# Layer with forgetting attention, S5 scan, memory attention and gated merge

A Trainium2 kernel in Tile, and a series of changes to it. Each change is traced through the code, then its result is given.

The kernel computes one layer over 2048 tokens of width 1024. `proj` normalises the tokens in chunks of 512, transposes them on TensorE and multiplies them by streamed weight tiles; operands are split into high and low parts, so `mm3` issues three matmuls per block of 128. ScalarE and VectorE take the sums out of PSUM, and DMAs store them in DRAM buffers such as `s["mkh"]`, which later phases load. The S5, GLU and memory branches are Python generators advanced beside the projections, and the forgetting attention is advanced beside the gate projections and the first part of the merge. PSUM tags A, B, C and F share eight banks; dependencies follow from tile accesses, and a slot returns once every accessor of its tile has finished.

## The inputs

The reference program's inputs, by name, type and shape:

~~~text
x: float32 [1, 2048, 1024]
mem: float32 [1, 256, 1024]
g_norm: float32 [1, 1024]
g_mem_norm: float32 [1, 1024]
g_final: float32 [1024]
w_in: float32 [1, 1024, 8716]
b_forget: float32 [1, 12]
b_merge: float32 [1, 3072]
w_mem_kv: float32 [1, 1024, 1024]
lam_re: float32 [1, 48, 64]
lam_im: float32 [1, 48, 64]
log_step: float32 [1, 48]
s5_b_re: float32 [1, 48, 64, 16]
s5_b_im: float32 [1, 48, 64, 16]
s5_c_re: float32 [1, 48, 16, 64]
s5_c_im: float32 [1, 48, 16, 64]
s5_d: float32 [1, 768]
w_glu: float32 [1, 768, 768]
b_glu: float32 [1, 768]
w_proj_fox: float32 [1, 768, 1024]
w_proj_s5: float32 [1, 768, 1024]
w_proj_mem: float32 [1, 512, 1024]
w_out: float32 [1, 1024, 1024]
~~~

## The kernel

This version passes the check below. Parts that the changes do not touch are left out, as marked.

~~~python
import concourse.bass as bass
import concourse.tile as tile
from concourse import mybir
F32 = mybir.dt.float32
F32R = mybir.dt.float32r
BF16 = mybir.dt.bfloat16
AF = mybir.ActivationFunctionType
ALU = mybir.AluOpType
AX = mybir.AxisListType
PSUM = bass.MemoryType.PSUM
D = 1024
L = 2048
NC = 4
CW = 512
KD = 8
ML = 256
DF = 768
H = 12
DH = 64
DM = 512
HM = 4
EPS = 1e-6
NEG = -1e30
TILES = [(n, i) for n, k in (("u", 6), ("v", 4), ("gs", 6), ("qm", 4), ("gm", 4), ("q", 6), ("k", 6), ("gf", 6), ("gl", 24))
         for i in range(k)]
NV = 268
COL0 = {"q": 0, "k": 768, "v": 1536, "fl": 2304, "gf": 2316, "u": 3084, "gs": 3852,
        "qm": 4620, "gm": 5132, "gl": 5644}
RATE = [1.7, 2.0, 4.0]
PB = 6
PN = 768
WARM = 40
GB = 5
PACE, LAG = 0.35, 10
PSB = {"A": 2, "B": 3, "C": 2, "F": 1}
PS2 = {"A": 3, "B": 3, "C": 1, "F": 1}
def fl32(ap):
    return ap.bitcast(F32)
class Layer:
    def __init__(self, tc, ins, out):
        self.tc, self.nc, self.i, self.out = tc, tc.nc, ins, out
        self.nfa = 0
    def pool(self, name, bufs=1, space=None, side=None):
        kw = dict(name=name, bufs=bufs)
        if space is not None:
            kw["space"] = space
        if side is not None:
            kw["side"] = side
        cm = self.tc.tile_pool(**kw)
        p = cm.__enter__()
        return p, (lambda: cm.__exit__(None, None, None))
    def dram(self, name, shape, dt=F32):
        return self.tc.dram_tile(shape, dt, name=name)
    def setup(self):
        nc, i = self.nc, self.i
        self.const, self.close_const = self.pool("const", side="right")
        self.wp, self.close_wp = self.pool("wp", side="right")
        self.ps, self.close_ps = self.pool("ps", space=PSUM)
        c = self.const
        self.eps = c.tile([128, 1], F32, name="eps")
        nc.vector.memset(self.eps, EPS)
        warm = c.tile([128, 1], F32, name="warm")
        nc.scalar.activation(warm, self.eps, AF.Sqrt)
        self.ident = c.tile([128, 128], F32, name="ident")
        nc.scalar.dma_start(out=self.ident, in_=i["ident"])
        self.g1 = c.tile([128, KD], F32, name="g1")
        nc.scalar.dma_start(out=self.g1, in_=i["g_norm"])
        self.identb = c.tile([128, 128], BF16, name="identb")
        nc.vector.tensor_copy(self.identb, self.ident)
        pw = self.psC()
        for n in range(WARM):
            nc.tensor.matmul(pw[:, :128], self.identb, self.identb, start=True, stop=True)
        s = {}
        for n, sh, dt in (
            ("qh", [DF, L], F32), ("ql", [DF, L], F32), ("kh", [DF, L], F32), ("kl", [DF, L], F32),
            ("vs", [H, 16, 128, 128], F32), ("gf", [DF, L], F32), ("gs", [DF, L], F32),
            ("gl", [3 * D, L], F32), ("gm", [DM, L], F32), ("qmh", [DM, L], F32), ("qml", [DM, L], F32),
            ("u", [6, 8, 128, 256], F32), ("kd", [48, 16, 128], F32), ("nf", [H, L], F32), ("yx", [DF, L], F32), ("yc", [6, 8, 128, 256], F32),
            ("ys", [DF, L], F32), ("ym", [DM, L], F32),
            ("mkh", [128, HM, ML], F32), ("mkl", [128, HM, ML], F32),
            ("mvh", [128, 2, DM], F32), ("mvl", [128, 2, DM], F32),
        ):
            s[n] = self.dram("s_" + n, sh, dt)
        self.s = s
    def constants(self):
        nc, i, c = self.nc, self.i, self.const
        mk = c.tile([128, 128], F32, name="mk")
        nc.sync.dma_start(out=mk, in_=i["mask"])
        self.maskb = c.tile([128, 128], BF16, name="maskb")
        nc.vector.tensor_copy(self.maskb, mk)
        self.gmn = c.tile([128, KD], F32, name="gmn")
        nc.sync.dma_start(out=self.gmn, in_=i["g_mem_norm"])
        self.bm = c.tile([128, 24], F32, name="bm")
        nc.sync.dma_start(out=self.bm, in_=i["b_merge"])
        self.bf = c.tile([H, 1], F32, name="bf")
        nc.sync.dma_start(out=self.bf, in_=i["b_forget"])
        self.bg = c.tile([128, 6], F32, name="bg")
        nc.sync.dma_start(out=self.bg, in_=i["b_glu"])
        for t in (self.bm, self.bg):
            nc.vector.tensor_scalar(out=t, in0=t, scalar1=0.5, scalar2=None, op0=ALU.mult)
    def psum(self, tag):
        return self.ps.tile([128, 512], F32, tag=tag, name="ps" + tag, bufs=self.banks[tag])
    def psA(self):
        return self.psum("A")
    def psB(self):
        return self.psum("B")
    def psC(self):
        return self.psum("C")
    def psF(self):
        return self.psum("F")
    def psFA(self):
        self.nfa = 1 - self.nfa
        return self.psum("AF"[self.nfa])
    def load_w(self, src, shape, pool=None, bufs=2):
        raw = self.wp.tile([128, 4 * NV], F32, tag="wraw", name="wraw", bufs=2)
        k, m = shape
        n = k * m
        self.nc.sync.dma_start(out=raw[:, :n], in_=src)
        hi, lo = ((pool or self.wp).tile([128, n if bufs == 1 else 1024], F32R, tag=t, name=t, bufs=bufs) for t in ("whi", "wlo"))
        self.split(hi[:, :n], lo[:, :n], raw[:, :n])
        return (hi[:, :n].rearrange("p (k m) -> p k m", k=k), lo[:, :n].rearrange("p (k m) -> p k m", k=k))
    def mm3(self, out, a, b, first, last):
        nc = self.nc
        nc.tensor.matmul(out, a[0], b[0], start=first, stop=False)
        nc.tensor.matmul(out, a[0], b[1], start=False, stop=False)
        nc.tensor.matmul(out, a[1], b[0], start=False, stop=last)
    def rsqrt(self, p, out, ssq, n):
        nc = self.nc
        v = p.tile([128, n], F32, tag="nv", name="nv", bufs=2)
        t = p.tile([128, n], F32, tag="nt", name="nt", bufs=2)
        nc.vector.tensor_scalar(out=v, in0=ssq, scalar1=1.0 / D, scalar2=EPS, op0=ALU.mult, op1=ALU.add)
        nc.scalar.activation(t, v, AF.Sqrt)
        nc.vector.reciprocal(out, t)
        nc.vector.tensor_mul(t, out, out)
        nc.vector.tensor_mul(t, t, v)
        nc.vector.tensor_scalar(out=t, in0=t, scalar1=-0.5, scalar2=1.5, op0=ALU.mult, op1=ALU.add)
        nc.vector.tensor_mul(out, out, t)
    def norm_T(self, src, nt, g, hi, lo, p, xb, split=False):
        nc = self.nc
        ssq = p.tile([128, 4], F32, tag="ssq", name="ssq", bufs=2)
        rst = p.tile([128, 4], F32, tag="rst", name="rst", bufs=2)
        xs = []
        for t in range(nt):
            x = p.tile([128, D], F32, tag="x", name="x", bufs=xb)
            nc.sync.dma_start(out=x, in_=src[t * 128:(t + 1) * 128, :])
            j = p.tile([128, D], F32, tag="junk", name="junk", bufs=1)
            nc.scalar.activation(j, x, AF.Square, accum_out=ssq[:, t:t + 1])
            xs.append(x)
        self.rsqrt(p, rst[:, :nt], ssq[:, :nt], nt)
        for t in range(nt):
            if t % 2 and split:
                nc.scalar.activation(xs[t], xs[t], AF.Copy, scale=rst[:, t:t + 1])
            else:
                nc.vector.tensor_scalar(out=xs[t], in0=xs[t], scalar1=rst[:, t:t + 1], scalar2=None, op0=ALU.mult)
        for k in range(KD):
            ps = self.psB()
            for t in range(nt):
                nc.tensor.transpose(ps[:, t * 128:(t + 1) * 128], xs[t][:, k * 128:(k + 1) * 128], self.ident)
            w = nt * 128
            nc.scalar.activation(hi[:, k, :], ps[:, :w], AF.Copy, scale=g[:, k:k + 1])
            nc.vector.scalar_tensor_tensor(out=lo[:, k, :], in0=ps[:, :w], scalar=g[:, k:k + 1],
                                           in1=fl32(hi[:, k, :]), op0=ALU.mult, op1=ALU.subtract)
    def open_h(self):
        hB, self.close_hB = self.pool("hB", side="left")
        self.ev, self.close_ev = self.pool("ev", side="left")
        hA, self.close_hA = self.pool("hA", side="left")
        self.hT = [tuple((hA, hB)[c // 2].tile([128, KD, CW], F32R, name=f"h{n}{c}") for n in "hl") for c in range(NC)]
    def norm_x(self, p, c, h=None):
        hi, lo = self.hT[c]
        a, n = (0, CW) if h is None else (h * 256, 256)
        src = self.i["x"][c * CW + a:c * CW + a + n, :]
        self.norm_T(src, n // 128, self.g1, hi[:, :, a:a + n], lo[:, :, a:a + n], p, 7, h == 0)
    def evt(self, tag, dt):
        return self.ev.tile([128, CW], dt, tag=tag, name=tag, bufs=2)
    def proj_mm(self, ps, w, c, a=0, n=CW):
        hh, hl = self.hT[c]
        ts = slice(a, a + n)
        for k in range(KD):
            self.mm3(ps[:, ts], (w[0][:, k, :], w[1][:, k, :]), (hh[:, k, ts], hl[:, k, ts]), k == 0, k == KD - 1)
    def proj_chunk(self, kind, j, w, c, ps=None):
        nc, s = self.nc, self.s
        if ps is None:
            ps = self.psF() if c >= 2 and kind == "gl" else self.psFA()
            self.proj_mm(ps, w, c)
        r = slice(j * 128, (j + 1) * 128)
        cs = slice(c * CW, (c + 1) * CW)
        if kind in ("q", "k", "qm"):
            sc = 0.125 if kind == "q" else 1.0
            hi = self.evt("ehi", F32R)
            lo = self.evt("elo", F32R)
            nc.scalar.activation(hi, ps, AF.Copy, scale=sc)
            if kind == "q":
                nc.vector.scalar_tensor_tensor(out=lo, in0=ps, scalar=sc, in1=fl32(hi), op0=ALU.mult, op1=ALU.subtract)
            else:
                nc.vector.tensor_sub(lo, ps, fl32(hi))
            nc.sync.dma_start(out=s[kind + "h"][r, cs], in_=fl32(hi))
            nc.sync.dma_start(out=s[kind + "l"][r, cs], in_=fl32(lo))
        elif kind in ("gf", "gs", "gm"):
            o = self.evt("ehi", F32)
            nc.scalar.activation(o, ps, AF.Tanh, scale=0.5)
            nc.vector.scalar_tensor_tensor(out=o, in0=o, scalar=1.0, in1=ps, op0=ALU.add, op1=ALU.mult)
            nc.sync.dma_start(out=s[kind][r, cs], in_=o)
        elif kind == "gl":
            o = self.evt("ehi", F32)
            nc.scalar.activation(o, ps, AF.Tanh, bias=self.bm[:, j:j + 1], scale=0.5)
            nc.sync.dma_start(out=s[kind][r, cs], in_=o)
        elif kind == "u":
            o = self.evt("ehi", F32).rearrange("p (t c) -> p t c", t=8)
            nc.vector.tensor_copy(o, ps.rearrange("p (c t) -> p t c", t=8))
            nc.sync.dma_start(out=s["u"][j].rearrange("t p c -> p t c")[:, :, c * 64:(c + 1) * 64], in_=o)
    def w_tile(self, n, pool=None, bufs=2):
        kind = TILES[n][0]
        return self.load_w(self.i["w_in"][n], (4, 256) if kind == "v" else (8, 128), pool, bufs)
    def load_v(self, src, n, p):
        raw = self.wp.tile([128, 4 * NV], F32, tag="wraw", name="wraw", bufs=2)
        self.nc.sync.dma_start(out=raw[:, :4 * n], in_=src)
        w = [p.tile([128, 4 * NV], F32R, tag=t, name=t, bufs=3)[:, :4 * n] for t in ("vhi", "vlo")]
        self.split(w[0], w[1], raw[:, :4 * n])
        return tuple(x.rearrange("p (k m) -> p k m", k=4) for x in w)
    def proj_v(self, g, p):
        nc, s = self.nc, self.s
        n = NV if g == 0 else 256
        src = self.i["w_v0"] if g == 0 else self.i["w_in"][4 + 2 * g:]
        wa = self.load_v(src[0], n, p) if g == 0 else self.w_tile(4 + 2 * g)
        wb = self.load_v(src[1], n, p)
        for t in range(16):
            hh, hl = self.hT[t // 4]
            ts = slice((t % 4) * 128, (t % 4 + 1) * 128)
            ps = self.psFA()
            for k in range(KD):
                w = (wa, wb)[k // 4]
                self.mm3(ps[:, :n], (hh[:, k, ts], hl[:, k, ts]), (w[0][:, k % 4, :], w[1][:, k % 4, :]),
                         k == 0, k == KD - 1)
            o = self.ev.tile([128, 4, 128], F32R, tag="ehi", name="ev_v", bufs=2)
            pv = ps[:, :256].rearrange("p (h d) -> p h d", h=4)
# ... lines 236 to 238 left out
            if g == 0:
                if t % 4 == 0:
                    zt = p.tile([128, 4, H], F32, tag="zt", name="zt", bufs=2)
                nc.scalar.copy(zt[:, t % 4, :], ps[:, 256:NV])
                if t % 4 == 3:
                    pz = self.psB()
                    for a in range(4):
                        nc.tensor.transpose(pz[0:H, a * 128:(a + 1) * 128], zt[:, a, :], self.ident)
                    c = t // 4
                    nc.vector.tensor_scalar(out=self.fz[:, c * CW:(c + 1) * CW], in0=pz[0:H, :], scalar1=self.bf,
                                            scalar2=None, op0=ALU.add)
    def forget(self, p):
        nc, z = self.nc, self.fz
        e = p.tile([H, L], F32, name="fe")
        nc.vector.scalar_tensor_tensor(out=e, in0=z, scalar=-1.0, in1=z, op0=ALU.mult, op1=ALU.max)
        nc.scalar.activation(e, e, AF.Exp, scale=-1.0)
        nc.scalar.activation(e, e, AF.Ln, bias=1.0)
        nc.vector.scalar_tensor_tensor(out=z, in0=z, scalar=0.0, in1=e, op0=ALU.min, op1=ALU.subtract)
        one = p.tile([H, 1], F32, name="fo")
        nc.vector.memset(one, 1.0)
        nc.vector.tensor_tensor_scan(e, one.to_broadcast([H, L]), z, 0.0, ALU.mult, ALU.subtract)
        nc.sync.dma_start(out=self.s["nf"], in_=e)
    def proj_kv(self, p):
        nc, s = self.nc, self.s
        mh = p.tile([128, KD, ML], F32R, name="mh")
        ml = p.tile([128, KD, ML], F32R, name="ml")
        self.norm_T(self.i["mem"], 2, self.gmn, mh, ml, p, 2)
        for j in range(HM):
            w = self.load_w(self.i["w_kv"][j], (8, 128))
            ps = self.psB()
            for k in range(KD):
                self.mm3(ps[:, :ML], (w[0][:, k, :], w[1][:, k, :]), (mh[:, k, :], ml[:, k, :]), k == 0, k == KD - 1)
            o = self.ev.tile([128, 2, ML], F32R, tag="ehi", name="ev_k", bufs=2)
            nc.scalar.copy(o[:, 0, :], ps[:, :ML])
            nc.vector.tensor_sub(o[:, 1, :], ps[:, :ML], fl32(o[:, 0, :]))
            nc.sync.dma_start(out=s["mkh"][:, j, :], in_=fl32(o[:, 0, :]))
            nc.sync.dma_start(out=s["mkl"][:, j, :], in_=fl32(o[:, 1, :]))
            yield
        pst = [self.psC() for _ in range(2)]
        for q in range(4):
            w = self.load_w(self.i["w_kv"][HM + q], (2, 512))
            for t in range(2):
                for k in range(2):
                    kk = q * 2 + k
                    ts = slice(t * 128, (t + 1) * 128)
                    self.mm3(pst[t], (mh[:, kk, ts], ml[:, kk, ts]), (w[0][:, k, :], w[1][:, k, :]), kk == 0, kk == KD - 1)
            yield
        for t in range(2):
            hi = self.evt("ehi", F32R)
            lo = self.evt("elo", F32R)
            nc.scalar.copy(hi, pst[t])
            nc.vector.tensor_sub(lo, pst[t], fl32(hi))
            nc.sync.dma_start(out=s["mvh"][:, t, :], in_=fl32(hi))
            nc.sync.dma_start(out=s["mvl"][:, t, :], in_=fl32(lo))
    def proj(self):
        p, close = self.pool("x", side="right")
        self.norm_x(p, 0, 0)
        self.constants()
        ws = [self.w_tile(0), self.w_tile(1), self.w_tile(2, p, 1)]
        pss = [self.psA(), self.psA(), self.psF()]
        npc = 0
        for h in range(2):
            if h:
                self.norm_x(p, 0, 1)
            for n in range(3):
                self.proj_mm(pss[n], ws[n], 0, h * 256, 256)
        for c in range(NC):
            if c:
                self.norm_x(p, c)
            for n in range(3):
                if c:
                    pss[n], npc = self.psum("CCAAF"[npc % 5]), npc + 1
                    self.proj_mm(pss[n], ws[n], c)
                self.proj_chunk(*TILES[n], ws[n], c, pss[n])
        close()
        def tiles(a, b):
            for n in range(a, b):
                w = self.w_tile(n)
                for c in range(2 if TILES[n][0] == "gl" else NC):
                    self.proj_chunk(*TILES[n], w, c)
                    yield
        p, close = self.pool("x2", side="right")
        kv = self.proj_kv(p)
        for a, b in ((3, 6), (10, 11)):
            for n, _ in enumerate(tiles(a, b)):
                if n % 2 == 0:
                    next(kv, None)
        for _ in kv:
            pass
        close()
        p, close = self.pool("x3", side="right")
        self.fz = p.tile([H, L], F32, name="fz")
        for g in range(3):
            self.proj_v(g, p)
            if g == 0:
                self.forget(p)
        close()
        def side():
            for gen, rate in ((self.gen_s5(), RATE[0]), (self.gen_glu(), RATE[1]), (self.gen_mem(), RATE[2])):
                for _ in gen:
                    yield 1.0 / rate
            self.open_fox()
            yield 1e9
        side = side()
        due = 0.0
        for _ in tiles(11, len(TILES)):
            due += 1.0
            while due > 0.0:
                due -= next(side, 1e9)
        for _ in side:
            pass
    def gen_gl(self):
        for n in range(len(TILES) - 24, len(TILES)):
            w = self.w_tile(n)
            for c in (2, 3):
                ps = self.psF()
                hh, hl = self.hT[c]
                for k in range(KD):
                    self.mm3(ps, (w[0][:, k, :], w[1][:, k, :]), (hh[:, k, :], hl[:, k, :]), k == 0, k == KD - 1)
                    if k % 2 and k < KD - 1:
                        yield
                self.proj_chunk(*TILES[n], w, c, ps)
                yield
    def s5_exp(self, p, out, x):
        v = self.nc.vector
        n, r, a = (p.tile([128, 24], F32, tag=f"e{q}", name=f"e{q}") for q in range(3))
        b = p.tile([128, 24], mybir.dt.int32, tag="e3", name="e3")
# ... lines 366 to 376 left out
    def s5_reduce(self, t, n):
        v = self.nc.vector
        v.tensor_scalar(out=n, in0=t, scalar1=0.15915494309189535, scalar2=12582912.0, op0=ALU.mult, op1=ALU.add)
        v.tensor_scalar(out=n, in0=n, scalar1=-12582912.0, scalar2=None, op0=ALU.add)
        for c in (6.28125, 2029.0 / 1048576.0, 3.0199159819e-7):
            v.scalar_tensor_tensor(out=t, in0=n, scalar=-c, in1=t, op0=ALU.mult, op1=ALU.add)
# ... lines 383 to 399 left out
    def cmul(self, outr, outi, ar, ai, br, bi, t):
        v = self.nc.vector
        v.tensor_mul(outr, ar, br)
        v.tensor_mul(t, ai, bi)
        v.tensor_sub(outr, outr, t)
        v.tensor_mul(outi, ar, bi)
        v.tensor_mul(t, ai, br)
        v.tensor_add(outi, outi, t)
    def s5_prep(self, q, p):
        nc, v, i = self.nc, self.nc.vector, self.i
        N = 24
        t24 = lambda pool, n: pool.tile([128, N], F32, tag=n, name=n)
# ... lines 412 to 424 left out
        ang = p.tile([128, 9, N], F32, name="ang")
        an = p.tile([128, 9, N], F32, name="an")
        sn = self.wi = q.tile([128, 9, N], F32, name="sn")
        cs = self.wr = q.tile([128, 9, N], F32, name="cs")
# ... lines 429 to 433 left out
        pr = self.pr = q.tile([128, 9, N], F32, name="pr")
        pi = self.pi = q.tile([128, 9, N], F32, name="pi")
# ... lines 436 to 443 left out
        self.prr = q.tile([128, 8, N], F32, name="prr")
        self.pir = q.tile([128, 8, N], F32, name="pir")
# ... lines 446 to 462 left out
        br, bi, tb = (q.tile([128, 512], F32, tag=n, name="b" + n)[:, :N * 16].rearrange("p (n h) -> p n h", h=16)
# ... lines 464 to 466 left out
        self.bbr, self.bbi, self.cr, self.ci = (q.tile([128, N, 16], F32, name=n) for n in ("bbr", "bbi", "cr", "ci"))
# ... lines 468 to 471 left out
        self.dd = q.tile([16, 48, 16], F32, name="dd")
        nc.sync.dma_start(out=self.dd, in_=i["s5_d"].rearrange("o (g h) -> o g h", h=16).partition_broadcast(16))
        v.tensor_mul(self.dd, self.dd, self.ident[0:16, 0:16].unsqueeze(1).to_broadcast([16, 48, 16]))
        self.m3 = [q.tile([128, 2, 128], F32, name=f"m3{a}") for a in range(2)]
        for a in range(2):
            nc.vector.memset(self.m3[a], 0.0)
    def s5_pair(self, q, a):
        nc, v, s = self.nc, self.nc.vector, self.s
        sh = [128, 8, 16]
        t = lambda n, w, bufs=1: q.tile([128, w], F32, tag=n, name=n, bufs=bufs)
        u = q.tile([128, 2, 256], F32, tag="u", name="u", bufs=1)
# ... lines 483 to 495 left out
        z = q.tile([128, 2, 144], F32, tag="z", name="z", bufs=1)
        bb = q.tile([128, 2, 16], F32, tag="bb", name="bb", bufs=1)
# ... lines 498 to 513 left out
        kd = q.tile([16, 2, 128], F32, tag="kd", name="kd", bufs=1)
# ... lines 515 to 549 left out
        hs = q.tile([128, 2, 256], F32, tag="hs", name="hs", bufs=1)
# ... lines 551 to 567 left out
        y = q.tile([128, 2, 256], F32, tag="y", name="y", bufs=1)
# ... lines 569 to 571 left out
    def gen_s5(self):
        q, close = self.pool("s5", side="right")
        p, closep = self.pool("s5p", side="right")
        self.s5_prep(q, p)
        closep()
        yield
        for a in range(24):
            yield from self.s5_pair(q, a)
        close()
    def mem_scores(self, p, hd, j, b, P):
# ... lines 582 to 588 left out
        nm, den, rd = (p.tile([128, 1], F32, tag=n, name=n, bufs=2) for n in ("mnm", "mden", "mrd"))
        nc.vector.reduce_max(nm, o, axis=AX.X, negate=True)
        nc.gpsimd.tensor_scalar(out=nm, in0=nm, scalar1=sc, scalar2=1.0, op0=ALU.mult, op1=ALU.mult)
        pr = p.tile([128, ML], F32, tag="mP", name="mP", bufs=4)
# ... lines 593 to 596 left out
    def mem_pv(self, p, hd, j, G, P):
# ... lines 598 to 600 left out
        for kt in range(2):
# ... lines 602 to 604 left out
            hi = p.tile([128, 512], F32R, tag="mhi", name="mhi", bufs=1)
            lo = p.tile([128, 512], F32R, tag="mlo", name="mlo", bufs=1)
# ... lines 607 to 615 left out
    def gen_mem(self):
        nc, s = self.nc, self.s
        p, close = self.pool("mem", side="right")
        self.mk = [p.tile([128, HM, ML], F32R, name=f"mk{a}") for a in range(2)]
        self.mv = [p.tile([128, 2, DM], F32R, name=f"mv{a}") for a in range(2)]
        for t, n in zip(self.mk + self.mv, ("mkh", "mkl", "mvh", "mvl")):
            nc.sync.dma_start(out=fl32(t), in_=s[n])
        for j in range(HM):
            for G in range(4):
                r, cs = slice(j * 128, (j + 1) * 128), slice(G * 512, (G + 1) * 512)
                hd = [p.tile([128, 512], F32R if n != "gm" else F32, tag="m" + n, name="m" + n, bufs=2)
# ... lines 627 to 629 left out
                P = []
# ... lines 631 to 635 left out
    def open_fox(self):
        self.fp, self.close_fp = self.pool("foxh", side="right")
        self.k0, self.q0 = self.fox_keys(0, 0), self.fox_q(0, 0)
    def fox_keys(self, h, c):
        nc, s, p = self.nc, self.s, self.fp
        r, ks = slice(h * DH, (h + 1) * DH), slice(c * 1024, (c + 1) * 1024)
        kk = p.tile([128, 1024], F32R, tag="kk", name="kk", bufs=3)
        v = p.tile([128, 8, 128], F32R, tag="v", name="v", bufs=3)
        nf = p.tile([128, 1024], F32, tag="nf", name="nf", bufs=3)
        nc.sync.dma_start(out=fl32(kk[0:64]), in_=s["kh"][r, ks])
        nc.sync.dma_start(out=fl32(kk[64:128]), in_=s["kl"][r, ks])
        nc.sync.dma_start(out=nf, in_=s["nf"][h:h + 1, ks].partition_broadcast(128))
        nc.sync.dma_start(out=fl32(v), in_=s["vs"][h, c * 8:(c + 1) * 8].rearrange("t p d -> p t d"))
        return kk, v, nf
    def fox_q(self, h, c):
        nc, s, p = self.nc, self.s, self.fp
        r, cs = slice(h * DH, (h + 1) * DH), slice(c * 512, (c + 1) * 512)
        q = []
        for n in ("qh", "ql"):
            t = p.tile([128, 512], F32R, tag=n, name=n, bufs=2)
            for a in range(2):
                nc.sync.dma_start(out=fl32(t[a * 64:(a + 1) * 64]), in_=s[n][r, cs])
            q.append(t)
        return q
    def fox_scores(self, p, hd, q, G, P):
        nc = self.nc
        for b in range(2):
# ... lines 663 to 665 left out
            pr = p.tile([128, L], F32, tag="P", name="P", bufs=self.pb)
            nch = (nk + 511) // 512
            mx = p.tile([128, 4], F32, tag="mx", name="mx", bufs=4)
# ... lines 669 to 682 left out
            nm, den, rd = (p.tile([128, 1], F32, tag=n, name=n, bufs=4) for n in ("nm", "den", "rd"))
# ... lines 684 to 691 left out
    def fox_pv(self, p, h, hd, G, P):
# ... lines 693 to 696 left out
        gf = p.tile([64, 256], F32, tag="gf", name="gf", bufs=2)
        nc.sync.dma_start(out=gf, in_=s["gf"][r, cs])
        for kp in range(G + 1):
            ps = self.psB()
            t = p.tile([128, 2, 512], F32R, tag="Pt", name="Pt", bufs=3)
# ... lines 702 to 725 left out
        t = p.tile([128, 256], F32, tag="ot", name="ot", bufs=1)
        nc.scalar.copy(t, po[:, 256:512])
        nc.vector.tensor_add(t, po[:, 0:256], t)
        o = p.tile([64, 256], F32, tag="oo", name="oo", bufs=2)
# ... lines 730 to 733 left out
    def gen_fox(self):
        p, self.close_f = self.pool("fox", side="right")
        prev = None
        nxt = self.k0
        hd, q = [], None
        for h in range(H):
            hd = [nxt]
            for G in range(8):
                if G % 2 == 0:
                    q = self.fox_q(h, G // 2) if h or G else self.q0
                if G == 2:
                    hd.append(self.fox_keys(h, 1))
                if G == 5 and h + 1 < H:
                    nxt = self.fox_keys(h + 1, 0)
                P = []
                sc = self.fox_scores(p, hd, q, G, P)
                pv = self.fox_pv(p, *prev) if prev else iter(())
                n = prev[2] + 1 if prev else 0
                for b, _ in enumerate(sc):
                    yield
                    for _ in range(n * b // 2, n * (b + 1) // 2):
                        next(pv)
                        yield
                for _ in pv:
                    pass
                prev = (h, hd, G, P)
        for _ in self.fox_pv(p, *prev):
            yield
    def gen_glu(self):
        nc, s = self.nc, self.s
        p, close = self.pool("glu", side="right")
        t = lambda n, dt=F32, bufs=2: p.tile([128, CW], dt, tag=n, name=n, bufs=bufs)
# ... lines 766 to 799 left out
        close()
    def split(self, hi, lo, x, sc=1.0):
        self.nc.gpsimd.tensor_scalar(out=hi, in0=x, scalar1=sc, scalar2=1.0, op0=ALU.mult, op1=ALU.mult)
        if sc == 1.0:
            self.nc.vector.tensor_sub(lo, x, fl32(hi))
        else:
            self.nc.vector.scalar_tensor_tensor(out=lo, in0=x, scalar=sc, in1=fl32(hi), op0=ALU.mult, op1=ALU.subtract)
    SRC = [("ys", k, 1) for k in range(6)] + [("ym", k, 2) for k in range(4)] + [("yx", k, 0) for k in range(6)]
    def ytile(self, dt=F32R):
        i, self.ny = self.ny, self.ny + 1
        p, n = (self.yp, 12) if i % 22 < 12 and i < 80 else (self.yq, 10)
        return p.tile([128, 1024], dt, tag="y", name="ymg", bufs=n)
    def merge_load(self, c, part):
        for n, k, _ in part:
            raw = self.yp.tile([128, CW], F32, tag="yr", name="yr", bufs=2)
            (self.nc.scalar if c else self.nc.sync).dma_start(out=raw, in_=self.s[n][k * 128:(k + 1) * 128, c * CW:(c + 1) * CW])
            y = self.ytile()
            self.split(y[:, :CW], y[:, CW:], raw)
            self.ys.append((y[:, :CW], y[:, CW:]))
    def merge_gate(self, p, br, m, c, bufs=GB):
        t = p.tile([128, CW], F32, tag="g", name="g", bufs=bufs)
        self.nc.sync.dma_start(out=t, in_=self.s["gl"][br * D + m * 128:br * D + (m + 1) * 128, c * CW:(c + 1) * CW])
        return t
    def merge_w(self, m, part, pool=None):
        return [self.load_w(self.i["w_proj"][2 * m + a], (5, 128), pool) for a in range(2)] if part == 0 else \
            [self.load_w(self.i["w_proj_x"][m], (6, 128), pool, 1 if pool else 2)]
    def gen_merge0(self):
# ... lines 827 to 829 left out
        self.mg = [self.yp.tile([128, KD, CW], F32, name="mg0")]
# ... lines 831 to 845 left out
    def merge_out(self):
        nc, s, i = self.nc, self.s, self.i
        p, close = self.pool("mrg", side="right")
        self.yq = p
        self.merge_load(0, self.SRC[10:])
        gfin = p.tile([128, D], F32, name="gfin")
# ... lines 852 to 854 left out
        for c in range(NC):
            if c:
                self.merge_load(c, self.SRC[len(self.ys):])
                mg.append(p.tile([128, KD, CW], F32, name=f"mg{c}"))
            ys, self.ys = self.ys, []
            m_c = mg[c]
            for m in range(KD):
                pss = {0: self.psA(), 1: self.psB(), 2: self.psC()} if c else {0: self.psA()}
                ws = (self.merge_w(m, 0) if c else [None, None]) + self.merge_w(m, 1, p if c else None)
                cnt = {0: 6, 1: 6, 2: 4}
                for kk, (n, k, br) in enumerate(self.SRC):
                    if br in pss:
                        w, q = ws[min(kk // 5, 2)], kk - 5 * min(kk // 5, 2)
                        self.mm3(pss[br], (w[0][:, q, :], w[1][:, q, :]), ys[kk], k == 0, k == cnt[br] - 1)
                g = {}
                for br in (1, 2, 0):
                    if br in pss:
                        t = g[br] = self.merge_gate(p, br, m, c)
                        nc.vector.scalar_tensor_tensor(out=t, in0=t, scalar=1.0, in1=pss[br], op0=ALU.add, op1=ALU.mult)
                if c:
                    nc.gpsimd.tensor_add(g[1], g[1], g[2])
                nc.gpsimd.tensor_add(m_c[:, m, :], g[0], g[1] if c else m_c[:, m, :])
        wo = {}
        for n in range(2):
            for q in range(4):
                raw = self.wp.tile([128, 4 * NV], F32, tag="wraw", name="wraw", bufs=2)
                nc.sync.dma_start(out=raw[:, :1024], in_=i["w_out"][n * 4 + q])
                for a in range(2):
                    w = ytile()
                    self.split(w[:, :512], w[:, 512:], raw[:, a * 512:(a + 1) * 512])
                    wo[n, 2 * q + a] = (w[:, :512], w[:, 512:])
        for t in range(16):
            m_c = mg[t // 4][:, :, (t % 4) * 128:(t % 4 + 1) * 128]
            hi = self.wp.tile([128, KD, 128], F32R, tag="whi", name="whi", bufs=2)
            lo = self.wp.tile([128, KD, 128], F32R, tag="wlo", name="wlo", bufs=2)
            self.split(hi, lo, m_c)
            x = ytile(F32)
            nc.sync.dma_start(out=x, in_=i["x"][t * 128:(t + 1) * 128, :])
            j = ytile(F32)
            ssq, r = (p.tile([128, 2], F32, tag=q, name=q, bufs=2) for q in ("ssq", "rs"))
            for n in range(2):
                ns = slice(n * 512, (n + 1) * 512)
                ps = self.psFA()
                for k in range(KD):
                    self.mm3(ps, (hi[:, k, :], lo[:, k, :]), wo[n, k], k == 0, k == KD - 1)
                nc.vector.scalar_tensor_tensor(out=x[:, ns], in0=ps, scalar=0.5, in1=x[:, ns], op0=ALU.mult, op1=ALU.add)
                nc.scalar.activation(j[:, ns], x[:, ns], AF.Square, accum_out=ssq[:, n:n + 1])
            nc.vector.tensor_add(ssq[:, 0:1], ssq[:, 0:1], ssq[:, 1:2])
            self.rsqrt(p, r[:, 0:1], ssq[:, 0:1], 1)
            for n in range(2):
                ns = slice(n * 512, (n + 1) * 512)
                nc.vector.scalar_tensor_tensor(out=j[:, ns], in0=x[:, ns], scalar=r[:, 0:1], in1=gfin[:, ns],
                                               op0=ALU.mult, op1=ALU.mult)
                nc.sync.dma_start(out=self.out[t * 128:(t + 1) * 128, ns], in_=j[:, ns])
        close()
        self.close_yp()
    def run(self):
        self.pb = PB
        self.banks = PSB
        self.pe = None
        self.setup()
        self.open_h()
        self.proj()
        self.close_hA()
        self.close_ps()
        self.banks = PS2
        self.ps, self.close_ps = self.pool("ps2", space=PSUM)
        fox = self.gen_fox()
        def fill():
            yield from self.gen_gl()
            self.close_ev()
            self.close_hB()
            yield from self.gen_merge0()
        fill = fill()
        marks = []
        due = 0.0
        for n, _ in enumerate(fox):
            marks.append(self.pe)
            due += PACE
            while due >= 1.0:
                due -= 1.0
                if n >= LAG and marks[n - LAG] is not None:
                    with self.tc.issue_after(marks[n - LAG].ins):
                        next(fill, None)
                else:
                    next(fill, None)
        for _ in fill:
            pass
        self.close_f()
        self.close_fp()
        self.merge_out()
        self.close_ps()
        self.close_wp()
        self.close_const()
def host_arrays(x, mem, g_norm, g_mem_norm, g_final, w_in, b_forget, b_merge, w_mem_kv,
                lam_re, lam_im, log_step, s5_b_re, s5_b_im, s5_c_re, s5_c_im, s5_d,
                w_glu, b_glu, w_proj_fox, w_proj_s5, w_proj_mem, w_out):
    import numpy as np
    a = {}
    f = lambda v: np.ascontiguousarray(np.asarray(v))
    cols = lambda v: f(np.asarray(v).reshape(-1, 128).T)
    a["x"], a["mem"] = f(x[0]), f(mem[0])
    a["g_norm"], a["g_mem_norm"] = cols(g_norm[0]), cols(g_mem_norm[0])
    a["g_final"] = f(g_final).reshape(1, D)
    W = np.asarray(w_in[0])
    def wt(m):
        kk = m.shape[0] // 128
        return np.ascontiguousarray(m.reshape(kk, 128, m.shape[1]).transpose(1, 0, 2)).reshape(128, -1)
    hg = lambda n: np.arange(n).reshape(-1, 8, 16).transpose(0, 2, 1).reshape(-1)
    tiles = []
    for kind, j in TILES:
        c0 = COL0[kind]
        if kind == "v":
            m = W[(j % 2) * 512:(j % 2 + 1) * 512, c0 + (j // 2 + 1) * 256:c0 + (j // 2 + 2) * 256]
        else:
            m = W[:, c0 + j * 128:c0 + (j + 1) * 128]
            if kind in ("u", "gs"):
                m = m[:, hg(128)]
        tiles.append(wt(m))
    a["w_in"] = np.stack(tiles)
    vf = np.concatenate([W[:, COL0["v"]:COL0["v"] + 256], W[:, COL0["fl"]:COL0["fl"] + H]], 1)
    a["w_v0"] = np.stack([wt(vf[j * 512:(j + 1) * 512]) for j in range(2)])
    K = np.asarray(w_mem_kv[0])
    a["w_kv"] = np.stack([wt(K[:, j * 128:(j + 1) * 128]) for j in range(4)]
                         + [wt(K[j * 256:(j + 1) * 256, DM:]) for j in range(4)])
    G = np.asarray(w_glu[0])[hg(DF)][:, hg(DF)]
    a["w_glu"] = np.stack([wt(G[:, j * 128:(j + 1) * 128]) for j in range(6)])
    P = np.concatenate([np.asarray(w_proj_s5[0])[hg(DF)], np.asarray(w_proj_mem[0]), np.asarray(w_proj_fox[0])], 0)
    a["w_proj"] = np.stack([wt(P[b * 640:(b + 1) * 640, m * 128:(m + 1) * 128]) for m in range(8) for b in range(2)])
    a["w_proj_x"] = np.stack([wt(P[1280:, m * 128:(m + 1) * 128]) for m in range(8)])
    O = np.asarray(w_out[0])
    a["w_out"] = np.stack([wt(O[q * 256:(q + 1) * 256, n * 512:(n + 1) * 512]) for n in range(2) for q in range(4)])
    a["b_forget"] = f(b_forget[0]).reshape(H, 1)
    a["b_merge"], a["b_glu"] = cols(b_merge[0]), cols(np.asarray(b_glu[0])[hg(DF)])
    pl = lambda v: f(np.asarray(v).reshape(24, 128).T)
# ... lines 990 to 998 left out
def kernel(**inputs):
# ... lines 1000 to 1005 left out
    ins = {n: nc.dram_tensor("in_" + n, a.shape, mybir.dt.from_np(a.dtype), kind="ExternalInput").ap()
           for n, a in arrays.items()}
    out = nc.dram_tensor("out_0", (L, D), F32, kind="ExternalOutput").ap()
# ... lines 1009 to 1013 left out
~~~

## The check

Each version is built for the chip and then run in the instruction-level simulator with its race detector on. The run must end, and the outputs must be finite and agree with the reference within bounds. A version can fail by a data race (a PSUM bank conflict among them), a semaphore race, a deadlock, NaN or inf, wrong values, a read of memory that it has not written, or a refusal by the build. The simulator fills memory that was never written with NaN and refuses most reads of bytes that still belong to an earlier tile. Tile gives a tile its slot at its first write; tiles of one tag take their slots in the order in which the code first writes them, while other ready work may be reordered; a deadlock over slots is found when the kernel is built.

## Change 1, to the kernel above

This one passes the check and is taken as given; some later changes start from it.

~~~diff
--- before.py
+++ after.py
@@ -26,14 +26,13 @@
 NV = 268
 COL0 = {"q": 0, "k": 768, "v": 1536, "fl": 2304, "gf": 2316, "u": 3084, "gs": 3852,
         "qm": 4620, "gm": 5132, "gl": 5644}
-RATE = [1.7, 2.0, 4.0]
+RATE = [1.6, 2.0, 4.0]
 PB = 6
 PN = 768
-WARM = 40
+WARM = 0
 GB = 5
-PACE, LAG = 0.35, 10
+PACE, LAG = 0.35, 8
 PSB = {"A": 2, "B": 3, "C": 2, "F": 1}
-PS2 = {"A": 3, "B": 3, "C": 1, "F": 1}
 def fl32(ap):
     return ap.bitcast(F32)
 class Layer:
@@ -99,7 +98,7 @@
         for t in (self.bm, self.bg):
             nc.vector.tensor_scalar(out=t, in0=t, scalar1=0.5, scalar2=None, op0=ALU.mult)
     def psum(self, tag):
-        return self.ps.tile([128, 512], F32, tag=tag, name="ps" + tag, bufs=self.banks[tag])
+        return self.ps.tile([128, 512], F32, tag=tag, name="ps" + tag, bufs=PSB[tag])
     def psA(self):
         return self.psum("A")
     def psB(self):
@@ -273,8 +272,7 @@
             nc.vector.tensor_sub(o[:, 1, :], ps[:, :ML], fl32(o[:, 0, :]))
             nc.sync.dma_start(out=s["mkh"][:, j, :], in_=fl32(o[:, 0, :]))
             nc.sync.dma_start(out=s["mkl"][:, j, :], in_=fl32(o[:, 1, :]))
-            yield
-        pst = [self.psC() for _ in range(2)]
+        pst = [self.psA() for _ in range(2)]
         for q in range(4):
             w = self.load_w(self.i["w_kv"][HM + q], (2, 512))
             for t in range(2):
@@ -282,7 +280,6 @@
                     kk = q * 2 + k
                     ts = slice(t * 128, (t + 1) * 128)
                     self.mm3(pst[t], (mh[:, kk, ts], ml[:, kk, ts]), (w[0][:, k, :], w[1][:, k, :]), kk == 0, kk == KD - 1)
-            yield
         for t in range(2):
             hi = self.evt("ehi", F32R)
             lo = self.evt("elo", F32R)
@@ -317,15 +314,13 @@
                 for c in range(2 if TILES[n][0] == "gl" else NC):
                     self.proj_chunk(*TILES[n], w, c)
                     yield
+        for _ in tiles(3, 6):
+            pass
         p, close = self.pool("x2", side="right")
-        kv = self.proj_kv(p)
-        for a, b in ((3, 6), (10, 11)):
-            for n, _ in enumerate(tiles(a, b)):
-                if n % 2 == 0:
-                    next(kv, None)
-        for _ in kv:
+        self.proj_kv(p)
+        close()
+        for _ in tiles(10, 11):
             pass
-        close()
         p, close = self.pool("x3", side="right")
         self.fz = p.tile([H, L], F32, name="fz")
         for g in range(3):
@@ -910,15 +905,11 @@
         self.close_yp()
     def run(self):
         self.pb = PB
-        self.banks = PSB
         self.pe = None
         self.setup()
         self.open_h()
         self.proj()
         self.close_hA()
-        self.close_ps()
-        self.banks = PS2
-        self.ps, self.close_ps = self.pool("ps2", space=PSUM)
         fox = self.gen_fox()
         def fill():
             yield from self.gen_gl()
~~~

## Change 2, on top of change 1

~~~diff
--- before.py
+++ after.py
@@ -264,7 +264,7 @@
         self.norm_T(self.i["mem"], 2, self.gmn, mh, ml, p, 2)
         for j in range(HM):
             w = self.load_w(self.i["w_kv"][j], (8, 128))
-            ps = self.psB()
+            ps = self.psA()
             for k in range(KD):
                 self.mm3(ps[:, :ML], (w[0][:, k, :], w[1][:, k, :]), (mh[:, k, :], ml[:, k, :]), k == 0, k == KD - 1)
             o = self.ev.tile([128, 2, ML], F32R, tag="ehi", name="ev_k", bufs=2)
@@ -272,7 +272,8 @@
             nc.vector.tensor_sub(o[:, 1, :], ps[:, :ML], fl32(o[:, 0, :]))
             nc.sync.dma_start(out=s["mkh"][:, j, :], in_=fl32(o[:, 0, :]))
             nc.sync.dma_start(out=s["mkl"][:, j, :], in_=fl32(o[:, 1, :]))
-        pst = [self.psA() for _ in range(2)]
+            yield
+        pst = [self.psC() for _ in range(2)]
         for q in range(4):
             w = self.load_w(self.i["w_kv"][HM + q], (2, 512))
             for t in range(2):
~~~

The change takes the key accumulator of `proj_kv` from `psA`, takes `pst` from `psC`, and adds a `yield` at the end of the key loop. Two things are to be checked: whether the two "C" slots are free for both `pst` tiles across the value loop, and whether the call in `proj` executes the body that writes `mkh`, `mkl`, `mvh` and `mvl` before `gen_mem` loads them.

`PSB["C"]` is 2, and each `pst` tile is 512 × 4 = 2048 bytes, one bank. Earlier takes of C are `"CCAAF"[npc % 5]` at `npc` 0, 1, 5 and 6, each read by the `proj_chunk` two lines below; `pw` has no write because `WARM` is 0. Two C slots would be free for the value loop, so the slot counts are not what breaks this version.

The added `yield` stands inside `for j in range(HM):`, and one `yield` makes the whole of `proj_kv` a generator function. `proj` contains the bare statement `self.proj_kv(p)`: it builds a generator object, drops it, and executes not one line of the body. No `norm_T` on `mem`, no matmul and no store to `mkh`, `mkl`, `mvh` or `mvl` is emitted, and `close()` follows at once.

Later `gen_mem` runs `nc.sync.dma_start(out=fl32(t), in_=s[n])`, with `n` equal to `"mkh"` first. All 128 × 4 × 256 elements of that buffer were never written, so the load reads the NaN fill.

Verdict: it produces NaN or inf.

Result: the version produced NaN or inf.

~~~text
NonfiniteError: s_mkh_95 has 131072 nan elements, 100%
~~~

## Change 3, on top of change 1

~~~diff
--- before.py
+++ after.py
@@ -29,7 +29,6 @@
 RATE = [1.6, 2.0, 4.0]
 PB = 6
 PN = 768
-WARM = 0
 GB = 5
 PACE, LAG = 0.35, 8
 PSB = {"A": 2, "B": 3, "C": 2, "F": 1}
@@ -56,19 +55,28 @@
         self.wp, self.close_wp = self.pool("wp", side="right")
         self.ps, self.close_ps = self.pool("ps", space=PSUM)
         c = self.const
+        self.ident = c.tile([128, 128], F32, name="ident")
+        nc.sync.dma_start(out=self.ident, in_=i["ident"])
+        self.identb = c.tile([128, 128], BF16, name="identb")
+        nc.vector.tensor_copy(self.identb, self.ident)
+        mk = c.tile([128, 128], F32, name="mk")
+        nc.sync.dma_start(out=mk, in_=i["mask"])
+        self.maskb = c.tile([128, 128], BF16, name="maskb")
+        nc.vector.tensor_copy(self.maskb, mk)
+        self.g1 = c.tile([128, KD], F32, name="g1")
+        nc.sync.dma_start(out=self.g1, in_=i["g_norm"])
+        self.gmn = c.tile([128, KD], F32, name="gmn")
+        nc.sync.dma_start(out=self.gmn, in_=i["g_mem_norm"])
         self.eps = c.tile([128, 1], F32, name="eps")
         nc.vector.memset(self.eps, EPS)
-        warm = c.tile([128, 1], F32, name="warm")
-        nc.scalar.activation(warm, self.eps, AF.Sqrt)
-        self.ident = c.tile([128, 128], F32, name="ident")
-        nc.scalar.dma_start(out=self.ident, in_=i["ident"])
-        self.g1 = c.tile([128, KD], F32, name="g1")
-        nc.scalar.dma_start(out=self.g1, in_=i["g_norm"])
-        self.identb = c.tile([128, 128], BF16, name="identb")
-        nc.vector.tensor_copy(self.identb, self.ident)
-        pw = self.psC()
-        for n in range(WARM):
-            nc.tensor.matmul(pw[:, :128], self.identb, self.identb, start=True, stop=True)
+        self.bm = c.tile([128, 24], F32, name="bm")
+        nc.sync.dma_start(out=self.bm, in_=i["b_merge"])
+        self.bf = c.tile([H, 1], F32, name="bf")
+        nc.sync.dma_start(out=self.bf, in_=i["b_forget"])
+        self.bg = c.tile([128, 6], F32, name="bg")
+        nc.sync.dma_start(out=self.bg, in_=i["b_glu"])
+        for t in (self.bm, self.bg):
+            nc.vector.tensor_scalar(out=t, in0=t, scalar1=0.5, scalar2=None, op0=ALU.mult)
         s = {}
         for n, sh, dt in (
             ("qh", [DF, L], F32), ("ql", [DF, L], F32), ("kh", [DF, L], F32), ("kl", [DF, L], F32),
@@ -81,22 +89,6 @@
         ):
             s[n] = self.dram("s_" + n, sh, dt)
         self.s = s
-    def constants(self):
-        nc, i, c = self.nc, self.i, self.const
-        mk = c.tile([128, 128], F32, name="mk")
-        nc.sync.dma_start(out=mk, in_=i["mask"])
-        self.maskb = c.tile([128, 128], BF16, name="maskb")
-        nc.vector.tensor_copy(self.maskb, mk)
-        self.gmn = c.tile([128, KD], F32, name="gmn")
-        nc.sync.dma_start(out=self.gmn, in_=i["g_mem_norm"])
-        self.bm = c.tile([128, 24], F32, name="bm")
-        nc.sync.dma_start(out=self.bm, in_=i["b_merge"])
-        self.bf = c.tile([H, 1], F32, name="bf")
-        nc.sync.dma_start(out=self.bf, in_=i["b_forget"])
-        self.bg = c.tile([128, 6], F32, name="bg")
-        nc.sync.dma_start(out=self.bg, in_=i["b_glu"])
-        for t in (self.bm, self.bg):
-            nc.vector.tensor_scalar(out=t, in0=t, scalar1=0.5, scalar2=None, op0=ALU.mult)
     def psum(self, tag):
         return self.ps.tile([128, 512], F32, tag=tag, name="ps" + tag, bufs=PSB[tag])
     def psA(self):
@@ -134,7 +126,7 @@
         nc.vector.tensor_mul(t, t, v)
         nc.vector.tensor_scalar(out=t, in0=t, scalar1=-0.5, scalar2=1.5, op0=ALU.mult, op1=ALU.add)
         nc.vector.tensor_mul(out, out, t)
-    def norm_T(self, src, nt, g, hi, lo, p, xb, split=False):
+    def norm_T(self, src, nt, g, hi, lo, p, xb):
         nc = self.nc
         ssq = p.tile([128, 4], F32, tag="ssq", name="ssq", bufs=2)
         rst = p.tile([128, 4], F32, tag="rst", name="rst", bufs=2)
@@ -147,10 +139,7 @@
             xs.append(x)
         self.rsqrt(p, rst[:, :nt], ssq[:, :nt], nt)
         for t in range(nt):
-            if t % 2 and split:
-                nc.scalar.activation(xs[t], xs[t], AF.Copy, scale=rst[:, t:t + 1])
-            else:
-                nc.vector.tensor_scalar(out=xs[t], in0=xs[t], scalar1=rst[:, t:t + 1], scalar2=None, op0=ALU.mult)
+            nc.vector.tensor_scalar(out=xs[t], in0=xs[t], scalar1=rst[:, t:t + 1], scalar2=None, op0=ALU.mult)
         for k in range(KD):
             ps = self.psB()
             for t in range(nt):
@@ -168,7 +157,7 @@
         hi, lo = self.hT[c]
         a, n = (0, CW) if h is None else (h * 256, 256)
         src = self.i["x"][c * CW + a:c * CW + a + n, :]
-        self.norm_T(src, n // 128, self.g1, hi[:, :, a:a + n], lo[:, :, a:a + n], p, 7, h == 0)
+        self.norm_T(src, n // 128, self.g1, hi[:, :, a:a + n], lo[:, :, a:a + n], p, 7)
     def evt(self, tag, dt):
         return self.ev.tile([128, CW], dt, tag=tag, name=tag, bufs=2)
     def proj_mm(self, ps, w, c, a=0, n=CW):
@@ -264,7 +253,7 @@
         self.norm_T(self.i["mem"], 2, self.gmn, mh, ml, p, 2)
         for j in range(HM):
             w = self.load_w(self.i["w_kv"][j], (8, 128))
-            ps = self.psB()
+            ps = self.psA()
             for k in range(KD):
                 self.mm3(ps[:, :ML], (w[0][:, k, :], w[1][:, k, :]), (mh[:, k, :], ml[:, k, :]), k == 0, k == KD - 1)
             o = self.ev.tile([128, 2, ML], F32R, tag="ehi", name="ev_k", bufs=2)
@@ -290,10 +279,8 @@
     def proj(self):
         p, close = self.pool("x", side="right")
         self.norm_x(p, 0, 0)
-        self.constants()
         ws = [self.w_tile(0), self.w_tile(1), self.w_tile(2, p, 1)]
         pss = [self.psA(), self.psA(), self.psF()]
-        npc = 0
         for h in range(2):
             if h:
                 self.norm_x(p, 0, 1)
@@ -303,10 +290,7 @@
             if c:
                 self.norm_x(p, c)
             for n in range(3):
-                if c:
-                    pss[n], npc = self.psum("CCAAF"[npc % 5]), npc + 1
-                    self.proj_mm(pss[n], ws[n], c)
-                self.proj_chunk(*TILES[n], ws[n], c, pss[n])
+                self.proj_chunk(*TILES[n], ws[n], c, None if c else pss[n])
         close()
         def tiles(a, b):
             for n in range(a, b):
~~~

The change moves the constant loads into `setup`, removes the warm-up and the `split` option of `norm_T`, uses `psA` for the memory keys, and lets `proj_chunk` allocate PSUM when `c` is nonzero. Two things are to be checked: whether each `proj_chunk` call reads a PSUM tile holding its own chunk's product, and whether the key tiles free the "A" slots before `pst` needs both.

For `c` equal to 0, `pss` holds A, A and F, filled by `proj_mm` in two halves of 256 columns. The second half's opening matmul clears the bank's written bits; the Trainium skill's PSUM page says it leaves data alone, and the first half is already complete. For `c` of 1 to 3 the argument is `None`, so `proj_chunk` takes `psFA()` and runs `self.proj_mm(ps, w, c)` with its own `w` and `c`. The `tensor_copy` of kind `"u"` then reads that same `ps`, which frees its A or F slot for the alternating tiles.

The four key tiles use the two A slots in turn. Their readers, `nc.scalar.copy` and `tensor_sub`, need the key sum and a slot of `ehi`, which its store DMAs return; neither needs `pst`. Both A slots thus come free, and the two `pst` tiles take them until their copies.

`setup` now assigns `maskb`, `gmn`, `bm`, `bf` and `bg` before `proj`, and both `norm_T` calls pass exactly seven arguments after `self`.

Verdict: it passes the check.

Result: the version passed the check.

## Change 4, on top of change 1

~~~diff
--- before.py
+++ after.py
@@ -26,13 +26,14 @@
 NV = 268
 COL0 = {"q": 0, "k": 768, "v": 1536, "fl": 2304, "gf": 2316, "u": 3084, "gs": 3852,
         "qm": 4620, "gm": 5132, "gl": 5644}
-RATE = [1.6, 2.0, 4.0]
+RATE = [1.7, 2.0, 4.0]
 PB = 6
 PN = 768
-WARM = 0
+WARM = 40
 GB = 5
-PACE, LAG = 0.35, 8
+PACE, LAG = 0.35, 10
 PSB = {"A": 2, "B": 3, "C": 2, "F": 1}
+PS2 = {"A": 3, "B": 3, "C": 1, "F": 1}
 def fl32(ap):
     return ap.bitcast(F32)
 class Layer:
@@ -264,7 +265,7 @@
         self.norm_T(self.i["mem"], 2, self.gmn, mh, ml, p, 2)
         for j in range(HM):
             w = self.load_w(self.i["w_kv"][j], (8, 128))
-            ps = self.psB()
+            ps = self.psA()
             for k in range(KD):
                 self.mm3(ps[:, :ML], (w[0][:, k, :], w[1][:, k, :]), (mh[:, k, :], ml[:, k, :]), k == 0, k == KD - 1)
             o = self.ev.tile([128, 2, ML], F32R, tag="ehi", name="ev_k", bufs=2)
~~~

The change restores `WARM` to 40, `RATE`, `LAG` and the table `PS2`, and takes the key accumulator of `proj_kv` from `psA`. Two things are to be checked: whether `pw`, written by the warm-up matmuls and never read, gives its "C" slot back to later tiles, and whether the key accumulators release the "A" slots before both `pst` tiles are written.

`pw` is taken from `psC` and written by 40 matmuls into its first 128 columns, each reading `identb`, which `tensor_copy` fills beforehand. Those matmuls are its only accessors, so its slot is released when the last has finished; a missing reader holds nothing back. `PSB["C"]` is 2, and the next C tiles come at `c` equal to 1 through `"CCAAF"[npc % 5]`. Their first matmul has `start` true at `k == 0`, so nothing of the warm-up enters their sums.

The key loop takes four A tiles, one per `j`, over two slots. Each is written by 24 matmuls and read by `nc.scalar.copy` and `tensor_sub`, both emitted before the next `j`. These readers wait for that sum and for an `ehi` slot, which the `mkh` and `mkl` stores return, and `tensor_sub` also for the copy; none of this needs `pst`. After the fourth key tile both slots are therefore released, and `pst[0]` and `pst[1]` take them until their own copies.

`psum` still indexes `PSB`, so the restored `PS2` changes no slot count. `RATE` and `LAG` set the interleaving and the `issue_after` edges, at the values of the kernel above, and `n >= LAG` keeps `marks[n - LAG]` in range.

Verdict: it passes the check.

Result: the version passed the check.

## Change 5, on top of change 1

~~~diff
--- before.py
+++ after.py
@@ -264,7 +264,7 @@
         self.norm_T(self.i["mem"], 2, self.gmn, mh, ml, p, 2)
         for j in range(HM):
             w = self.load_w(self.i["w_kv"][j], (8, 128))
-            ps = self.psB()
+            ps = self.psA()
             for k in range(KD):
                 self.mm3(ps[:, :ML], (w[0][:, k, :], w[1][:, k, :]), (mh[:, k, :], ml[:, k, :]), k == 0, k == KD - 1)
             o = self.ev.tile([128, 2, ML], F32R, tag="ehi", name="ev_k", bufs=2)
~~~

The change takes the memory-key accumulator in `proj_kv` from `psA` instead of `psB`. Two things are to be checked: whether each key tile's two readers, `nc.scalar.copy` and `tensor_sub`, finish before its "A" slot is written again, and whether both "A" slots come free for the two `pst` tiles that are held open together through the value loop.

Each key tile is written by `KD` × 3 = 24 matmuls into `ps[:, :ML]`. `nc.scalar.copy(o[:, 0, :], ps[:, :ML])` reads it, and `tensor_sub` reads it again together with `o[:, 0, :]`, so VectorE follows ScalarE. The slot is released only after every accessor, both readers included. Key tiles 0 and 1 take the two A slots, and tiles 2 and 3 wait for those releases; the readers need nothing from a later tile, so each sum is read before it is overwritten.

`pst` is two further A tiles, first written at `kk == 0`, after all four key tiles in code order. The last key tiles are freed by their copy and subtraction, whose output `o` has two `ehi` slots returned by the `mkh` and `mkl` stores. That chain never reaches `pst`, so both slots come free. In the value loop only `load_w` and the `pst` matmuls are emitted, and the next A request, from `tiles(10, 11)`, follows the closing copies. Two tiles in two slots fit.

Verdict: it passes the check.

Result: the version passed the check.

## Change 6, on top of change 3

~~~diff
--- before.py
+++ after.py
@@ -253,7 +253,7 @@
         self.norm_T(self.i["mem"], 2, self.gmn, mh, ml, p, 2)
         for j in range(HM):
             w = self.load_w(self.i["w_kv"][j], (8, 128))
-            ps = self.psA()
+            ps = self.psB()
             for k in range(KD):
                 self.mm3(ps[:, :ML], (w[0][:, k, :], w[1][:, k, :]), (mh[:, k, :], ml[:, k, :]), k == 0, k == KD - 1)
             o = self.ev.tile([128, 2, ML], F32R, tag="ehi", name="ev_k", bufs=2)
~~~

The change takes the memory-key accumulator in `proj_kv` from `psB` instead of `psA`. Two things are to be checked: whether the three "B" slots that `norm_T` has used for its transposes are released before the key matmuls write them, and whether each key tile keeps its sum until both `nc.scalar.copy` and `tensor_sub` have read it.

`PSB["B"]` is 3. In `proj_kv`, `norm_T` takes eight B tiles, one per `k`, each filled by two transposes and read by `nc.scalar.activation` into `hi` and by `scalar_tensor_tensor` into `lo`. Those readers need the transposes, `g` and `hi`, and write `mh` and `ml`, which have storage of their own. They need nothing from a key tile. The key tiles are B tiles 9 to 12 in code order, so the first waits until one of the last three transpose tiles has been read and released. That release always arrives, and no circle can form.

Each key tile gets 24 matmuls, with `start` true at `k == 0` and `stop` true on the last. `nc.scalar.copy` reads it into `o[:, 0, :]`, and `tensor_sub` reads it again along with that result. The slot returns only after both, so the fourth key tile cannot overwrite a sum still being read. Their `ehi` slots come back through the `mkh` and `mkl` stores.

`pst` keeps its two A slots; the earlier A tiles have their readers in `proj_chunk`, emitted before `proj_kv` is called.

Verdict: it passes the check.

Result: the version passed the check.
